# A change to a kernel

A Trainium2 kernel in raw Bass for eight cores. Each change is traced through the code before it is run; then its result is given, and at the end why.

## The inputs

From the reference program:

~~~python
D_MODEL = 1024
BATCH = 1
SEQ = 512
DEPTH = 1
RWKV_HEAD_DIM = 64
RWKV_WIDTH = D_MODEL // 2
RWKV_HEADS = RWKV_WIDTH // RWKV_HEAD_DIM
RWKV_DECAY_LORA = 64
RWKV_AAA_LORA = 64
RWKV_GATE_LORA = 128
RWKV_LN_EPS = 64e-5
HGRN_HEAD_DIM = 128
HGRN_WIDTH = D_MODEL // 2
HGRN_HEADS = HGRN_WIDTH // HGRN_HEAD_DIM
HGRN_VALUE_DIM = HGRN_WIDTH // HGRN_HEADS
HGRN_CHUNK = 64
F_FLOOR = 1e-30
MLA_HEADS = 8
MLA_Q_RANK = D_MODEL // 4
MLA_KV_RANK = D_MODEL // 8
MLA_NOPE_DIM = 64
MLA_ROPE_DIM = 32
MLA_V_DIM = 64
MLA_WIDTH = MLA_HEADS * MLA_V_DIM
MLA_SCALE = (MLA_NOPE_DIM + MLA_ROPE_DIM) ** -0.5
Q_BLOCK = 128
ROPE_THETA = 10000.0
NEG_BIG = -1e30
N_BRANCHES = 3
D_FF = 2816
CONV_WIDTH = 3
NORM_EPS = 1e-6
RW_SIZES = (RWKV_WIDTH, RWKV_WIDTH, RWKV_WIDTH, RWKV_DECAY_LORA, RWKV_AAA_LORA, RWKV_GATE_LORA)
HG_SIZES = (HGRN_WIDTH, HGRN_WIDTH, HGRN_WIDTH, HGRN_WIDTH)
MLA_SIZES = (MLA_Q_RANK, MLA_KV_RANK, MLA_ROPE_DIM)
RW_COLS = sum(RW_SIZES)
~~~

The reference program's inputs, by name, type and shape, before any split over the cores:

~~~text
x: float32 [1, 512, 1024]
c: float32 [1, 1024]
positions: int32 [1, 512]
ada_w: float32 [1, 1024, 6144]
ada_b: float32 [1, 6144]
w_in: float32 [1, 1024, 7328]
rwkv_mu: float32 [1, 1792]
rwkv_w0: float32 [1, 512]
rwkv_w2: float32 [1, 64, 512]
rwkv_a0: float32 [1, 512]
rwkv_a2: float32 [1, 64, 512]
rwkv_g2: float32 [1, 128, 512]
rwkv_k_k: float32 [1, 512]
rwkv_k_a: float32 [1, 512]
rwkv_r_k: float32 [1, 8, 64]
rwkv_ln_w: float32 [1, 512]
rwkv_ln_b: float32 [1, 512]
hgrn_lb: float32 [1, 512]
hgrn_norm_w: float32 [1, 128]
mla_q_norm_w: float32 [1, 256]
mla_w_uq: float32 [1, 256, 768]
mla_kv_norm_w: float32 [1, 128]
mla_w_ukv: float32 [1, 128, 1024]
branch_proj_a: float32 [1, 512, 1024]
branch_proj_b: float32 [1, 512, 1024]
branch_proj_c: float32 [1, 512, 1024]
w_out: float32 [1, 1024, 1024]
ffn_w_up: float32 [1, 1024, 5632]
ffn_conv_w: float32 [1, 3, 5632]
ffn_conv_b: float32 [1, 5632]
ffn_w_down: float32 [1, 2816, 1024]
final_norm_w: float32 [1024]
~~~

## The kernel

This version passes the check below. Parts that the changes do not touch are left out, as marked.

~~~python
from contextlib import ExitStack
import numpy as np
import concourse.bass as bass
from concourse import mybir
F32 = mybir.dt.float32
F32R = mybir.dt.float32r
I32 = mybir.dt.int32
ALU = mybir.AluOpType
ACT = mybir.ActivationFunctionType
AX = mybir.AxisListType
CORES = 8
P = 128
T = 512
D = 1024
KD = D // P
FF = 2816
NF = FF // P
W = P
W0 = T - W
OWN = T // CORES
HALO = 2
ROWS = OWN + HALO
R0 = T - ROWS
RW_TILES = 4
CH = 64
PAIRS = T // P
CHUNKS = T // CH
HG = 4
ML = 8
NOPE, ROPE = 64, 32
# ... lines 31 to 40 left out
def make_constants():
# ... lines 42 to 59 left out
    c["freq"] = np.tile(inv, P // 16)[:, None].astype(np.float32)
# ... lines 61 to 67 left out
    at, off = {}, 0
    for k, v in c.items():
        at[k] = (off, off + v.shape[1])
# ... lines 71 to 147 left out
def trunk(nc, a, out):
    groups, tiles = plan(a)
    ctx = ExitStack()
    with ctx:
# ... lines 152 to 154 left out
        def sem(name):
            if name not in sems:
                sems[name] = ctx.enter_context(nc.semaphore(name))
            return sems[name]
# ... lines 159 to 176 left out
        GATES = sb("gates", [P, 6, T])
        G1 = sb("gate1", [P, D])
        G2 = sb("gate2", [P, D])
        PAD = sb("padded", [P, 4, T])
        arena = sb("arena", [P, 47, T])
        banks = ctx.enter_context(nc.psum_tensor("bank", [P, 8, T], F32))
        ps = [banks[:, b, :] for b in range(8)]
        def cst(name):
            lo, hi = CONST_AT[name]
            return const[:, lo:hi]
# ... lines 187 to 193 left out
        def four(u):
            return arena[:, u, :].rearrange("p (a t) -> p a t", a=4)
# ... lines 196 to 200 left out
        HALO_VALID = small[:, 64:65]
# ... lines 202 to 209 left out
        VALID, VROW = GATES[:, 5, :], arena[0:1, 24, :]
        EARLY = [flat(arena[:, 27 + 4 * i:31 + 4 * i, :]) for i in range(5)]
        K, V, DEC, AA, KK = (arena[:, 4 * i:4 * i + 4, :] for i in range(5))
        R, YV = four(20), four(21)
# ... lines 214 to 217 left out
        LORA, LW = arena[:, 28, :], arena[:, 29, :]
# ... lines 219 to 224 left out
        WY = flat(arena[:, 35:37, :]).rearrange("p (e h g f) -> p e h g f", e=2, h=2, g=2)
        VTK = arena[:, 37, :].rearrange("p (q f) -> p q f", q=PAIRS)
        ar_space = flat(arena[:, 38:41, :])
        AR = [ar_space[:, 640 * i:640 * i + 640] for i in range(2)]
        QT, GL = ar_space[:, 1280:1408], ar_space[:, 1408:1536]
        PP, PINV, BH, KH = (arena[:, i, :] for i in (41, 42, 43, 44))
        KTOK = [arena[:, i, :].rearrange("p (q f) -> p q f", q=PAIRS) for i in (45, 46)]
        SCR = arena[:, 45, :]
        YSQ, BONUS = four(45), four(46)
        GW = arena[:, 17, :]
# ... lines 235 to 247 stand in the diff
        CKV, KR, KRR = arena[:, 4, :], arena[:, 5, :], arena[:, 6, :]
        MSQ = arena[:, 7, 0:2 * W].rearrange("p (k t) -> p k t", k=2)
        CQ_ROOT = arena[:, 7, 2 * W:3 * W]
        MSK, CKV_ROOT = arena[:, 13, :], arena[:, 12, :]
        WUQ, WUK, WUV = arena[:, 8:10, :], arena[:, 10, :], arena[:, 11, :]
        WROPE, WROT = (arena[:, i, :].rearrange("p (k n) -> p k n", k=2) for i in (0, 1))
        ROT = arena[:, 2, :].rearrange("p (w t) -> p w t", w=2)
        SIN, COS, ANG, RED = (PAD[:, i, :] for i in range(4))
# ... lines 256 to 269 left out
        MOD_ORDER = [0, 4, 1, 5, 2, 6, 3, 7]
# ... lines 271 to 325 left out
        def split_part(buf, u, i):
            m0, m1 = tiles[i][3]
            return buf[:, u % 2, 0:KD * (m1 - m0)].rearrange("p (k n) -> p k n", k=KD)
        def freed(i):
            return sem(f"bank_free{i % 2}"), i // 2 + 1
        tile_at = {(t[0], t[1]): i for i, t in enumerate(tiles)}
        STEP = {"f": 1, "i": 1, "ckv": 1, "kr": 1, "gate": 1, "proj": 1, "q": 4, "o": 4, "cq": 4, "ada": 8, "mod": 1}
        DEPTH = {"proj": 4, "mod": 1}
# ... lines 334 to 340 stand in the diff
        LEAD = 5
        unit_pair = {units[u]: units[u - 1] for u in range(1, len(units)) if tiles[units[u]][2] == tiles[units[u - 1]][2]}
        first_step = {}
        for n, (i, k, _) in enumerate(FILL):
# ... lines 345 to 350 left out
        def _(sp):
            rows = [("ada_b", V_ADA, 48), ("rwkv_mu", V_MU, 14), ("rwkv_w0", V_W0, 4), ("rwkv_a0", V_A0, 4),
# ... lines 353 to 355 left out
            def load(g):
                kind, parts, nk, n = groups[g]
                if reuse.get(g):
                    sp.wait_ge(sem(reuse[g][0]), reuse[g][1])
                for src, off, w in parts:
                    sp.dma_start(by_k(g)[:, :, off:off + w], src).then_inc(sem(landed[g][0]), 16)
            early = MOD_ORDER
            for name, r0, n in rows:
                sp.dma_start(vrows[r0:r0 + n, :], a[name].rearrange("(r p) -> r p", p=P)).then_inc(sem("ld_vec"), 16)
            cw = a["ffn_conv_w"].rearrange("(r p) -> r p", p=P)
            sp.dma_start(crow[0:88, 0, :], cw[0:88, :]).then_inc(sem("ld_vec"), 16)
            sp.dma_start(crow[0:44, 1, :], cw[88:132, :]).then_inc(sem("ld_vec"), 16)
            sp.dma_start(crow[44:88, 1, :], a["ffn_conv_b"].rearrange("(r p) -> r p", p=P)).then_inc(sem("ld_vec"), 16)
            sp.dma_start(VROW, a["valid"].rearrange("(o t) -> o t", o=1)).then_inc(sem("ld_valid"), 16)
# ... lines 370 to 375 left out
            for g in early[2:] + list(range(len(MOD_ORDER), len(groups))):
                load(g)
                if g == g_of("rw", 4):
                    sp.wait_ge(sem("mod_row"), 1)
                    sp.dma_start(LW[0:64, :], a["rwkv_w2"][0]).then_inc(sem("ld_lora"), 16)
# ... lines 381 to 396 stand in the diff
                    sp.dma_start(by_head(WUV, NOPE), ukv[:, :, NOPE:P]).then_inc(sem("ld_mla"), 16)
                    for k in range(2):
                        sp.dma_start(by_head(WROPE[:, k, :], ROPE), uq[:, k, :, NOPE:QK]).then_inc(sem("ld_mla"), 16)
                    sp.wait_ge(sem("tile_ready"), tile_at["kr", 0] + 1)
                    sp.dma_start(SMASK, a["score_mask"]).then_inc(sem("ld_smask"), 16)
                    sp.dma_start(XR[0:OWN, :], a["x"][T - OWN:T, :]).then_inc(sem("ld_rows"), 16)
                    sp.dma_start(XR[OWN:ROWS, :], a["x"][R0:T - OWN, :]).then_inc(sem("ld_rows"), 16)
                    sp.dma_start(FIN[0:OWN, :], a["final_norm_w"].partition_broadcast(OWN)).then_inc(sem("ld_rows"), 16)
            for half in range(2):
                sp.wait_ge(sem("result"), half + 1)
                sp.dma_start(out[:, 512 * half:512 * half + 512], XN[0:OWN, 512 * half:512 * half + 512]
                             ).then_inc(sem("stored"), 16)
            sp.wait_ge(sem("stored"), 32)
        @block.gpsimd
        def _(pool):
            for g in range(G_UP):
                for i in (i for i in units if tiles[i][2] == g):
# ... lines 414 to 417 left out
                    pool.wait_ge(sem("w_hi"), u + 1)
                    if u >= 2:
# ... lines 420 to 425 stand in the diff
        @block.tensor
        def _(pe):
# ... lines 428 to 431 left out
            def row_sums(g, o):
                pe.wait_ge(sem(landed[g][0]), landed[g][1])
                for k in range(KD):
# ... lines 435 to 437 left out
            def products(i, k0, k1, o):
# ... lines 439 to 469 left out
                else:
                    rows = {"gate": hrows, "out": YT, "up": H2T}.get(kind)
# ... lines 472 to 484 left out
            def point():
                n = done_steps[point_no[0]]
                point_no[0] += 1
                for i, k0, k1 in FILL[taken[0]:n]:
                    if k0 == 0:
                        bank[0] = tile_bank(i)
                        if tiles[i][0] == "proj":
                            pe.wait_ge(sem(("rw_out", "hg_out", "oc_copied")[tiles[i][1] // 2]), (1, 1, ML)[tiles[i][1] // 2])
                    products(i, k0, k1, bank[0])
                taken[0] = min(n, len(FILL))
# ... lines 495 to 501 left out
            def x_tile(d):
                if d >= 4:
                    pe.wait_ge(sem("xt_copied"), d - 3)
                for t in range(4):
                    if d == 0:
                        pe.wait_ge(sem("x_normed"), t + 1)
                    q = pe.transpose(ps[2 + d % 4][:, P * t:P * (t + 1)], xtok[:, t, P * d:P * (d + 1)], ident)
                q.then_inc(sem("xt_turned"), 1)
            def mod_row(n):
# ... lines 511 to 514 left out
                row_sums(MOD_ORDER[n], ps[n % 2]).then_inc(sem("mod_row"), 1)
            def mod_col(n):
                if n >= 2:
                    pe.wait_ge(sem("mod_read"), n - 1)
                if n == 1:
                    pe.wait_ge(sem("small_read"), 3)
                pe.wait_ge(sem("mod_row_copied"), n + 1)
# ... lines 522 to 530 stand in the diff
            def sum_over_features(src, nk, o):
                for k in range(nk):
                    q = pe.matmul(o, ones, src[:, k, :], start=k == 0, stop=k == nk - 1)
                return q
            def rw_tile(i):
                products(i, 0, KD, tile_bank(i))
# ... lines 537 to 557 left out
            def half_of(x):
                return slice(64 * x, 64 * x + 64)
            for j in range(RW_TILES):
                ar = AR[j % 2]
                pe.wait_ge(sem("rw_hats"), j + 1)
                if j == 0:
                    pe.wait_ge(sem("kk_norm_read"), RW_TILES)
                blocks = [(p, c, slice(CH * (2 * p + c), CH * (2 * p + c) + CH)) for p in range(PAIRS) for c in range(2)]
# ... lines 566 to 569 left out
                for p, c, tok in blocks[-2:]:
                    for w, left in enumerate((BB, KB)):
                        for h in range(2):
                            q = pe.matmul(ps[6 + h][half_of(c), 256 + CH * w:256 + CH * w + CH], left[half_of(h), tok],
                                          ar[half_of(h), T + CH * c:T + CH * c + CH], start=True, stop=True)
                q.then_inc(sem("pairs_done"), 1)
                for p, c, tok in blocks:
                    for w, left in enumerate((BB, KB)):
                        for h in range(2):
# ... lines 579 to 592 stand in the diff
                    q.then_inc(sem("tok_turned"), 1)
                def turn(l):
                    pe.wait_ge(sem("t_added"), 6 * j + l + 1)
# ... lines 596 to 644 left out
                for h in range(2):
                    for g in range(2):
                        for c in range(2):
                            for e in range(2):
                                x = 256 * h + P * g
                                q = pe.matmul(ps[2 + e][half_of(c), x:x + P], TT[half_of(e), h, g, half_of(c)],
                                              AV[half_of(e), c, h, g, :], start=True, stop=True)
# ... lines 652 to 666 stand in the diff
                q.then_inc(sem("q_done"), 1)
                point()
                for c in range(1, CHUNKS - 1):
                    pe.wait_ge(sem("state_ready"), 8 * j + c + 1)
                    for h in range(2):
                        hs = slice(64 * h, 64 * h + 64)
                        q = pe.matmul(ps[2 + h][hs, 0:64], MT[hs, 64 * c:64 * c + 64], YH[hs, 64 * c:64 * c + 64],
# ... lines 674 to 679 left out
                for h in range(2):
                    hs, b = slice(64 * h, 64 * h + 64), ps[4 + h]
                    pe.matmul(b[hs, 0:W], WY[:, 1, h, 1, 64:128], RBK[:, h, 0, :], start=True, stop=False)
                    pe.matmul(b[hs, 0:W], VTK[:, PAIRS - 1, hs], RBK[:, h, 1, :], start=False, stop=True)
                    for c in range(2):
                        ch = CHUNKS - 2 + c
                        q = pe.matmul(b[hs, 64 * c:64 * c + 64], YH[hs, 64 * ch:64 * ch + 64], QT[hs, 64 * c:64 * c + 64],
                                      start=False, stop=True, skip_group_check=True)
                q.then_inc(sem("y_out"), 1)
            pe.wait_ge(sem("y_in"), RW_TILES)
            pe.matmul(ps[2], heads, YV.rearrange("p a t -> p (a t)"), start=True, stop=True).then_inc(sem("stat"), 1)
            pe.matmul(ps[5], heads, R.rearrange("p a t -> p (a t)"), start=True, stop=True).then_inc(sem("bonus_sum"), 1)
            def hgrn_turn(n):
                h = n % HG
                if n == 0:
                    pe.wait_ge(*freed(tile_at["i", HG - 1]))
# ... lines 696 to 702 stand in the diff
                for c in range(chunks):
                    q = pe.transpose(ps[3 + 2 * (n % 2)][:, P * c:P * (c + 1)], src[:, h, P * c:P * (c + 1)], ident)
                q.then_inc(sem("hg_tok_turned"), 1)
            def level(l):
                pe.wait_ge(sem("hg_factors"), l + 1)
                if l >= 3:
                    pe.wait_ge(sem("hg_masked"), l - 1)
                for h in range(HG):
                    if l == 0:
                        q = pe.matmul(ps[4][:, P * h:P * (h + 1)], HKW[:, h, :], HQ[:, h, :], start=True, stop=True)
# ... lines 713 to 732 left out
            pe.wait_ge(sem("hg_tok_copied"), 2 * HG)
# ... lines 734 to 752 left out
            pe.wait_ge(sem("ld_mla"), 6 * 16)
# ... lines 754 to 758 left out
            pe.matmul(ps[5], ones, HSCR.rearrange("p a t -> p (a t)"), start=True, stop=True).then_inc(sem("hg_summed"), 1)
# ... lines 760 to 771 left out
            pe.wait_ge(sem("rope_weights"), 1)
# ... lines 773 to 784 left out
            pe.wait_ge(sem("rope_keys"), ML - 1)
# ... lines 786 to 836 left out
            pe.wait_ge(sem("h2_ready"), KD + 1)
# ... lines 838 to 853 left out
        def _(act):
            steps = [0]
            def link(ins):
                steps[0] += 1
                ins.then_inc(sem("act_chain"), 1)
                act.wait_ge(sem("act_chain"), steps[0])
# ... lines 860 to 878 left out
            def read_out(i):
# ... lines 880 to 893 left out
                elif kind == "gate":
                    q = act.activation(GATES[0:ROWS, arg, :], b[0:ROWS, :], ACT.Sigmoid)
                    act.wait_ge(sem("rw_hats"), RW_TILES if arg < 4 else 1)
# ... lines 897 to 905 left out
            def point():
                for i in range(read_to[0], finished(point_no[0])):
                    read_out(i)
                read_to[0] = finished(point_no[0])
                u = staged[0]
                while u < len(units) and first_step[units[u]] - LEAD <= done_steps[point_no[0]]:
                    u += 1
                stage(u - 1)
                point_no[0] += 1
# ... lines 915 to 925 left out
            act.activation(LAST, col(V_C, 8), ACT.Sigmoid).then_inc(sem("small_read"), 1)
            act.wait_ge(sem("small_set"), 1)
            act.activation(X_ROOT, X_SQ, ACT.Sqrt, bias=EPS, scale=1.0 / D).then_inc(sem("small_read"), 1)
            act.wait_ge(sem("vec_in_psum"), 2)
            act.activation(VALID, ps[7], ACT.Copy).then_inc(sem("small_read"), 1)
            act.wait_ge(sem("small_read"), 3)
            for n in range(9):
# ... lines 933 to 940 left out
                for d in (2 * g % KD, 2 * g % KD + 1):
                    if g < 4:
                        act.wait_ge(sem("mod_read"), n)
                        act.activation(SHIFT[:, d, :], VALID, ACT.Copy, scale=mod[:, d:d + 1]).then_inc(sem("shift_masked"), 1)
# ... lines 945 to 949 left out
            act.activation(small[:, 44:48], small[:, 40:44], ACT.Exp).then_inc(sem("small_read"), 1)
# ... lines 951 to 965 left out
            def decays(j):
                if j == 0:
                    act.wait_ge(sem("log_summed"), RW_TILES)
# ... lines 969 to 976 left out
            for j in range(RW_TILES):
                def token_major(n, bank):
                    act.wait_ge(sem("tok_turned"), 4 * j + n + 2)
                    act.activation((VTK, KTOK[0], KTOK[1])[n], bank.rearrange("p (q f) -> p q f", q=PAIRS), ACT.Copy
                                   ).then_inc(sem("tok_copied"), 1)
# ... lines 982 to 992 stand in the diff
                for l in range(5):
                    if l == 2:
                        act.wait_ge(sem("akv_done"), j + 1)
                        act.activation(AV.rearrange("p c h g f -> p c (h g) f")[:, :, :, CH:P],
                                       banks[:, 6:8, 0:256].rearrange("p c (q f) -> p c q f", q=PAIRS), ACT.Copy).then_inc(sem("akv_copied"), 1)
# ... lines 998 to 1005 left out
                    if l in (2, 3) and j == RW_TILES - 1:
                        act.wait_ge(*freed(tile_at["f", HG - 1]))
                        if l == 2:
                            act.activation(HK, HZ, ACT.Sigmoid, scale=-1.0).then_inc(sem("hg_sig"), 1)
                        else:
                            act.wait_ge(sem("hg_sig"), 1)
                            act.activation(HF, HZ, ACT.Sigmoid).then_inc(sem("hg_sig"), 1)
# ... lines 1013 to 1022 left out
                for h in range(2):
                    hs = slice(64 * h, 64 * h + 64)
                    q = act.activation(YV[hs, j, :], ps[4 + h][hs, 0:W], ACT.Copy)
                q.then_inc(sem("y_in"), 1)
            def hgrn_token_major(n):
                act.wait_ge(sem("hg_tok_turned"), n + 1)
# ... lines 1029 to 1034 stand in the diff
            act.wait_ge(sem("stat"), 2)
            act.activation(YSQ.rearrange("p a t -> p (a t)"), ps[2], ACT.Sqrt, bias=REPS, scale=1.0 / CH
                           ).then_inc(sem("y_rooted"), 1)
            for l in range(1, 8):
# ... lines 1039 to 1043 left out
                if l == 2:
                    act.wait_ge(*freed(tile_at["o", HG - 1]))
                    act.activation(HO, HOG, ACT.Sigmoid).then_inc(sem("hg_og"), 1)
                if l == 4:
                    act.wait_ge(sem("angles"), 1)
                    act.activation(SIN, SIN, ACT.Sin)
                    act.activation(COS, COS, ACT.Sin).then_inc(sem("sines"), 1)
# ... lines 1051 to 1062 left out
            act.activation(HSCR.rearrange("p a t -> p (a t)"), ps[4], ACT.Square).then_inc(sem("hg_squared"), 1)
# ... lines 1064 to 1069 left out
            act.activation(HSCR.rearrange("p a t -> p (a t)"), ps[5], ACT.Sqrt, bias=EPS, scale=1.0 / P).then_inc(sem("hg_rooted"), 1)
# ... lines 1071 to 1078 left out
            act.wait_ge(sem("rope_key"), 1)
            for h in range(POOL_KEYS, ML):
                act.activation(KHD[NOPE:QK, h, :], KHD[NOPE:QK, 0, :], ACT.Copy).then_inc(sem("rope_keys"), 1)
# ... lines 1082 to 1123 left out
            for t in range(UP_TILES):
# ... lines 1125 to 1129 left out
                act.sem_inc(sem(f"bank_free{i % 2}"), 1)
# ... lines 1131 to 1143 left out
        def _(dve):
            steps = [0]
            def link(ins):
                steps[0] += 1
                ins.then_inc(sem("dve_chain"), 1)
                dve.wait_ge(sem("dve_chain"), steps[0])
            mul, add, sub = ALU.mult, ALU.add, ALU.subtract
            read_to, point_no = [N_RW], [0]
            def read_out(i):
                kind, arg, g, _ = tiles[i]
                b = ps[i % 2]
                if kind == "mod":
# ... lines 1156 to 1159 left out
                    else:
                        dve.wait_ge(sem("ld_gate_bias"), 32)
                        dst = (G1 if n < 12 else G2)[:, 256 * (n % 4):256 * (n % 4) + 256]
                        q = dve.tensor_tensor(dst, b[:, 0:256], dst, add)
                    q.then_inc(sem(f"bank_free{i % 2}"), 1)
                elif kind == "proj":
# ... lines 1166 to 1171 left out
                    dve.sem_inc(sem(f"bank_free{i % 2}"), 1)
# ... lines 1173 to 1178 left out
            def point():
                for i in range(read_to[0], finished(point_no[0])):
                    read_out(i)
                read_to[0] = finished(point_no[0])
                point_no[0] += 1
            dve.memset(small[:, 0:1], NORM_EPS)
            dve.memset(small[:, 1:2], RWKV_EPS).then_inc(sem("small_set"), 1)
            dve.wait_ge(sem("small_read"), 1)
            link(dve.memset(condw[:], 0.0))
            dve.tensor_tensor(condw[:, :, 0:1], LAST.unsqueeze(2), col(V_C, 8).unsqueeze(2), mul).then_inc(sem("small_set"), 1)
            dve.wait_ge(sem("small_read"), 2)
# ... lines 1190 to 1194 left out
            def copy_x(d):
                dve.wait_ge(sem("xt_turned"), d + 1)
                dve.tensor_copy(xn[:, d, :], ps[2 + d % 4]).then_inc(sem("xt_copied"), 1)
# ... lines 1198 to 1206 left out
            def h_low(d):
                dve.wait_ge(sem("h_hi"), d + 1)
                dve.tensor_tensor(hlo[:, d, :], xn[:, d, :], hhi[:, d, :].bitcast(F32), sub).then_inc(sem("h_split"), 1)
            def w_low(u):
# ... lines 1211 to 1215 left out
                dve.tensor_tensor(split_part(wlo, u, i), by_k(tiles[i][2])[:, :, m0:m1], split_part(whi, u, i).bitcast(F32), sub
                                  ).then_inc(sem("w_lo_early"), 1)
            def h_value(d):
                dve.wait_ge(sem("mod_read"), MOD_ORDER.index(4 + d // 2) + 1)
                dve.wait_ge(sem("shift_masked"), SHIFT_ORDER.index(d) + 1)
# ... lines 1221 to 1233 stand in the diff
                if n in (3, 5, 7):
                    h_low(n - 3)
                    h_low(n - 2)
            read_mod(MOD_ORDER[7])
# ... lines 1238 to 1242 left out
            dve.wait_ge(sem("h_value"), KD)
            dve.tensor_copy(hwin[:], xn[:, :, W0 - HALO:T]).then_inc(sem("h_window"), 1)
            dve.tensor_tensor(small[:, 40:44], col(V_LB, 4), col(V_LB, 4), sub).then_inc(sem("small_set"), 1)
            dve.wait_ge(sem("small_read"), 4)
# ... lines 1247 to 1253 left out
            def key_norm(j, k):
# ... lines 1255 to 1258 left out
                elif k < 5:
                    part = nrm[:, P * (k - 1):P * k]
# ... lines 1261 to 1282 left out
            for i in range(N_RW):
                kind, x = tiles[i][0], tiles[i][1]
                bk = ps[i % 2]
                dst = LORA if x == 12 else GL if x == 13 else R[:, x, :] if x < 4 else (K, V)[x // 4 - 1][:, x % 4, :]
# ... lines 1287 to 1295 left out
                dve.sem_inc(sem(f"bank_free{i % 2}"), 1)
                dve.sem_inc(sem("rw_mixed"), 1)
# ... lines 1298 to 1301 left out
                if x == 0:
# ... lines 1303 to 1308 left out
                    dve.wait_ge(sem("log_summed"), RW_TILES)
# ... lines 1310 to 1315 left out
            def tildes(j):
                dve.wait_ge(sem("rw_hats"), j + 1)
                if j:
                    dve.wait_ge(sem("tok_turned"), 4 * j)
# ... lines 1320 to 1342 stand in the diff
                    for _ in shape[1:-1]:
                        v = v.unsqueeze(1)
                    return v.broadcast_to(shape)
                square = [P, 2, PAIRS, CH]
                dve.wait_ge(sem("pairs_done"), j + 1)
                link(dve.tensor_tensor(TM, banks[:, 6:8, 0:256].rearrange("p h (q t) -> p h q t", q=PAIRS), over("pair", square), mul))
                dve.tensor_tensor(TM, TM, over("eye64", square), add).then_inc(sem("t_added"), 1)
                dve.wait_ge(sem("abr_done"), j + 1)
                for h in range(2):
                    dve.tensor_tensor(ABR[:, h, :, :, :], ps[2 + h].rearrange("p (w q t) -> p w q t", w=2, q=PAIRS), over("strict", square), mul
# ... lines 1353 to 1359 left out
                for l, n in enumerate((2, 4, 8, 16, 32)):
                    mask = cst("level")[:, 32 * l:32 * l + 32].unsqueeze(1).unsqueeze(1).broadcast_to([P, 2, PAIRS, 32])
                    dve.wait_ge(sem("y_done"), 5 * j + l + 1)
                    dve.tensor_tensor(YM.rearrange("p c h g n -> p c (h g) n"), banks[:, 4:6, 0:128].rearrange("p c (q n) -> p c q n", q=PAIRS),
                                      mask, mul).then_inc(sem("y_masked"), 1)
                    if l == 0:
                        tildes(j)
# ... lines 1367 to 1379 stand in the diff
                if j + 1 < RW_TILES:
                    hats(j + 1)
                else:
                    dve.wait_ge(sem("hg_sig"), 2)
                    for h in range(HG):
# ... lines 1385 to 1391 stand in the diff
                mt = MT.rearrange("p (q c f) -> p q c f", q=PAIRS, c=2)
                nn_ = NN.rearrange("p (q c f) -> p q c f", q=PAIRS, c=2)
                link(dve.tensor_tensor(chunks(MT), cst("eye64").unsqueeze(1).broadcast_to([P, CHUNKS, CH]), last, mul))
                for c in range(2):
                    b = ps[4 + c].rearrange("p (w q f) -> p w q f", w=2, q=PAIRS)
# ... lines 1397 to 1401 left out
                dve.tensor_tensor(QT, ps[6][:, 0:W], AR[j % 2][:, T:T + W], add).then_inc(sem("q_ready"), 1)
                point()
                for c in range(1, CHUNKS - 1):
                    dve.wait_ge(sem("state_step"), 6 * j + c)
                    for h in range(2):
# ... lines 1407 to 1416 stand in the diff
            link(dve.scalar_tensor_tensor(y, ps[2].rearrange("p (a t) -> p a t", a=4), -1.0 / CH, y, mul, add))
            dve.tensor_tensor(YSQ, y, y, mul).then_inc(sem("y_centred"), 1)
            dve.wait_ge(sem("bonus_sum"), 1)
            dve.tensor_tensor(BONUS, ps[5].rearrange("p (a t) -> p a t", a=4), V[:, :, W0:T], mul).then_inc(sem("bonus_ready"), 1)
            def finish(step):
                if step == 0:
                    dve.wait_ge(sem("y_rooted"), 1)
                    link(dve.reciprocal(YSQ, YSQ))
                elif step == 1:
                    link(dve.tensor_tensor(y, y, YSQ, mul))
                    for j in range(RW_TILES):
# ... lines 1428 to 1430 left out
                    link(dve.tensor_tensor(y, y, BONUS, add))
                else:
# ... lines 1433 to 1447 stand in the diff
                n = 2 ** (l - 1)
                k_, q_, f_, s_ = (halves(v, n) for v in (HKW, HQ, HFW, SUFW))
# ... lines 1450 to 1453 left out
                dve.tensor_tensor(halves(KN[l % 2], n)[:, :, 0, :], k_[:, :, 0, :], s_[:, :, 0, :], mul
                                  ).then_inc(sem("hg_factors"), 1)
                shape = [P, HG * W // (2 * n), n]
                link(dve.tensor_tensor(s_[:, :, 0, :], s_[:, :, 0, :], f_[:, :, 1, n - 1:n].broadcast_to(shape), mul))
                link(dve.tensor_tensor(f_[:, :, 1, :], f_[:, :, 1, :], f_[:, :, 0, n - 1:n].broadcast_to(shape), mul))
            def masked(l):
                dve.wait_ge(sem("hg_level"), l + 1)
                if l == 0:
                    dve.tensor_tensor(AT, ps[4].rearrange("p (h t) -> p h t", h=HG),
                                      ident.unsqueeze(1).broadcast_to([P, HG, P]), mul).then_inc(sem("hg_masked"), 1)
# ... lines 1464 to 1466 left out
                mask = consti[:, l - 1, :].unsqueeze(1).broadcast_to([P, HG, 64]).rearrange("p i (b n) -> p i b n", n=n)
                at = AT.rearrange("p h (b w n) -> p h b w n", w=2, n=n)[:, :, :, 1, :]
                dve.copy_predicated(at, mask, ps[7 - l % 2][:, 0:256].rearrange("p (i b n) -> p i b n", i=HG, n=n)
                                    ).then_inc(sem("hg_masked"), 1)
            dve.wait_ge(sem("ld_masks"), 16)
# ... lines 1472 to 1482 stand in the diff
                point()
            dve.tensor_tensor(HQ, HQ, HFW, mul).then_inc(sem("hg_masked"), 1)
# ... lines 1485 to 1494 left out
            link(dve.tensor_scalar(SIN, SIN, cst("rsign"), None, mul))
            q4 = slice(0, ROPE)
            dve.wait_ge(*freed(tile_at["kr", 0]))
# ... lines 1498 to 1510 stand in the diff
            link(dve.reciprocal(HSCR, HSCR))
            link(dve.tensor_tensor(HSCR, HSCR, HO, mul))
            dve.scalar_tensor_tensor(outs[:, 4:8, :], ps[4].rearrange("p (a t) -> p a t", a=4), col(V_HN), HSCR, mul, mul
# ... lines 1514 to 1516 left out
            for w, b, table in ((0, ps[4], COS), (1, ps[5], SIN)):
                q = dve.tensor_tensor(ROT[:, w, :].rearrange("p (j t) -> p j t", j=2), b[:, 0:2 * W].rearrange("p (j t) -> p j t", j=2),
                                      table[:, W0:T].unsqueeze(1).broadcast_to([P, 2, W]), mul)
            link(q)
            by_four = QH.rearrange("p (j i) t -> p i j t", i=4)
            for i in range(4):
                rows = slice(32 * i, 32 * i + 32)
                dve.tensor_tensor(by_four[NOPE:QK, i, :, :], ROT[rows, 0, :].rearrange("p (j t) -> p j t", j=2),
                                  ROT[rows, 1, :].rearrange("p (j t) -> p j t", j=2), add).then_inc(sem("rope_queries"), 1)
            point()
            dve.wait_ge(sem("rope_queries"), 4)
            dve.wait_ge(sem("rope_key"), 1)
# ... lines 1529 to 1531 left out
            dve.sem_inc(sem("arena_free"), 1)
# ... lines 1533 to 1540 left out
            def copy_head(h):
                dve.wait_ge(sem("oc_done"), h + 1)
                rows = slice(64 * (h % 2), 64 * (h % 2) + 64)
                dve.tensor_copy(outs[rows, 8 + h // 2, :], ps[6 + h % 2][rows, 0:W]).then_inc(sem("oc_copied"), 1)
# ... lines 1545 to 1561 left out
            for half in range(2):
# ... lines 1563 to 1566 left out
                dve.sem_inc(sem(f"bank_free{i % 2}"), 1)
# ... lines 1568 to 1580 left out
            dve.wait_ge(sem("h2_value"), KD)
            dve.tensor_scalar(H2T[:, :, 0:HALO], H2T[:, :, 0:HALO], HALO_VALID, None, mul).then_inc(sem("h2_ready"), KD + 1)
            def conv_vector(v, t):
                return v.rearrange("p (s f) -> p s f", s=2)[:, :, 2 * t:2 * t + 2].unsqueeze(3).broadcast_to([P, 2, 2, OWN])
            for t in range(UP_TILES):
# ... lines 1586 to 1594 left out
                dve.sem_inc(sem("conv_read"), 1)
# ... lines 1596 to 1622 left out
def core_masks(core):
    first = T - OWN * (core + 1)
    place = np.arange(T)
    query, key = place[W0:, None], place[None, :]
    seen = (key <= query) & ((key >= first) | (query < first))
    return (place >= first).astype(np.float32), np.where(seen, 0.0, -1e30).astype(np.float32)
def kernel(**inputs):
# ... lines 1630 to 1636 left out
    positions = np.ascontiguousarray(inputs["positions"])[0]
    cores = []
    for core in range(CORES):
# ... lines 1640 to 1651 left out
~~~

## The check

Each version is built for the chip and then run in the instruction-level simulator with its race detector on. The run must end, and the outputs must be finite and agree with the reference within bounds. A version can fail by a data race, a semaphore race, a deadlock, NaN or inf, wrong values, a read of memory that it has not written, or a refusal by the build. The simulator fills memory that was never written with NaN and refuses most reads of bytes that still belong to an earlier tile.

## Change 1, to the kernel above

~~~diff
--- before.py
+++ after.py
@@ -235,13 +235,14 @@
         HZ, HV, HQ, HOG = K, AA, four(16), four(22)
         HF, HK = HZ, DEC
         HFW, HKW, SUFW = four(23), four(24), four(25)
+        HGZ = arena[:, 31, :]
         QC = [arena[:, 26, 256 * i:256 * i + 256] for i in range(2)]
-        KN = [four(27), four(28)]
+        KN = [PAD[:, 2 + i, :].rearrange("p (a t) -> p a t", a=4) for i in range(2)]
         AT = four(29)
         HVT = arena[:, 30:34, :].rearrange("p h (c t) -> p h c t", c=4)
         HKT = flat(arena[:, 34:37, :]).rearrange("p (h c t) -> p h c t", h=HG, c=3)
         HS = four(37)
-        HSCR, ZERO = four(38), arena[:, 39, :]
+        HSCR, ZERO = four(38), HGZ
         HO = four(18)
         SUF = flat(arena[:, 41:44, :]).rearrange("p (h t) -> p h t", h=HG)
         CQ = arena[:, 19, 0:2 * W].rearrange("p (k t) -> p k t", k=2)
@@ -334,7 +335,7 @@
         FILL = [(i, k, k + STEP[t[0]]) for i, t in enumerate(tiles) if t[0] in STEP
                 for k in range(0, DEPTH.get(t[0], KD), STEP[t[0]])]
         N_RW = 2 * 7
-        POINTS = ([1, 2] + [2, 2] * 5 + [2, 2, 4] + [1] * 5) * RW_TILES
+        POINTS = ([3, 2] + [2, 2] * 5 + [2, 2, 2] + [1] * 5) * RW_TILES
         POINTS += [14, 2, 4, 3, 3, 3, 3, 2, 2] + [0, 0, 4, 3] + [2] + [1] * (ML - 1) + [8]
         done_steps = np.cumsum(POINTS).tolist()
         assert sum(POINTS) >= len(FILL), (sum(POINTS), len(FILL))
@@ -381,16 +382,16 @@
                     sp.dma_start(LW[64:128, :], a["rwkv_a2"][0]).then_inc(sem("ld_lora"), 16)
                     sp.dma_start(const[:, 2 * P:], a["const_f"][:, 2 * P:]).then_inc(sem("ld_const"), 16)
                 if g == g_of("rw_window", 2):
+                    sp.dma_start(ANG.bitcast(I32), a["positions"].partition_broadcast(P)).then_inc(sem("ld_pos"), 16)
                     sp.dma_start(consti[:].rearrange("p a b -> p (a b)"), a["const_i"]).then_inc(sem("ld_masks"), 16)
                     b = a["ada_b"].rearrange("(j d) -> j d", d=D)
                     sp.dma_start(G1[:], b[2].partition_broadcast(P)).then_inc(sem("ld_gate_bias"), 16)
                     sp.dma_start(G2[:], b[5].partition_broadcast(P)).then_inc(sem("ld_gate_bias"), 16)
                 if g == g_of("cq", 0):
-                    sp.dma_start(ANG.bitcast(I32), a["positions"].partition_broadcast(P)).then_inc(sem("ld_pos"), 16)
                     sp.wait_ge(sem("rw_hats"), RW_TILES)
                     sp.dma_start(GW, a["rwkv_g2"][0]).then_inc(sem("ld_lora"), 16)
                 if g == g_of("gate", 0) + 1:
-                    sp.wait_ge(sem("hg_tail"), 1)
+                    sp.wait_ge(sem("hg_tail"), HG)
                     for k in range(2):
                         sp.dma_start(by_head(WUQ[:, k, :], NOPE), uq[:, k, :, 0:NOPE]).then_inc(sem("ld_mla"), 16)
                     sp.dma_start(by_head(WUK, NOPE), ukv[:, :, 0:NOPE]).then_inc(sem("ld_mla"), 16)
@@ -420,6 +421,14 @@
                         pool.wait_ge(sem("tile_ready"), units[u - 2] + 1)
                     pool.tensor_tensor(split_part(wlo, u, i), by_k(g)[:, :, m0:m1], split_part(whi, u, i).bitcast(F32),
                                        ALU.subtract).then_inc(sem("w_lo"), 1)
+            pool.wait_ge(sem("ld_mla"), 6 * 16)
+            for k in range(2):
+                wr = WROPE[:, k, :].rearrange("p (h n) -> p h n", n=ROPE)
+                wx = WROT[:, k, :].rearrange("p (h n) -> p h n", n=ROPE)
+                pool.tensor_copy(wx[:, :, 0:16], wr[:, :, 16:32])
+                q = pool.tensor_copy(wx[:, :, 16:32], wr[:, :, 0:16])
+            q.then_inc(sem("rope_weights"), 1)
+            pool.wait_ge(sem("rope_weights"), 1)
             pool.wait_ge(sem("rope_key"), 1)
             for h in range(1, POOL_KEYS):
                 pool.tensor_copy(KHD[NOPE:QK, h, :], KHD[NOPE:QK, 0, :]).then_inc(sem("rope_keys"), 1)
@@ -522,9 +531,10 @@
                 for m in range(2):
                     q = pe.matmul(ps[6 + n % 2][:, m:m + 1], sums[:, n % 2, P * m:P * (m + 1)], ones[:, 0:1], start=True, stop=True)
                 q.then_inc(sem("mod_col"), 1)
+            for d in range(KD):
+                x_tile(d)
             for n in range(8):
                 mod_row(n)
-                x_tile(n)
                 if n:
                     mod_col(n - 1)
             mod_col(7)
@@ -579,14 +589,14 @@
                             q = pe.matmul(ps[2 + h][half_of(c), 256 * w + CH * p:256 * w + CH * p + CH], left[half_of(h), tok],
                                           ar[half_of(h), tok], start=True, stop=True)
                 q.then_inc(sem("abr_done"), 1)
+                point()
                 if j:
                     pe.wait_ge(sem("y_in"), j)
-                for p, c, tok in blocks:
+                for p, c, tok in sorted(blocks, key=lambda b: b[1]):
                     for h in range(2):
                         o = ps[4 + h][half_of(p % 2), P * c + CH * (p // 2):P * c + CH * (p // 2) + CH]
                         q = pe.matmul(o, ar[half_of(h), tok], cst("eye64")[half_of(h), :], start=True, stop=True)
                 q.then_inc(sem("tok_turned"), 1)
-                point()
                 def token_major(n, src, bank):
                     for p in range(PAIRS):
                         q = pe.transpose(bank[:, P * p:P * (p + 1)], src[:, P * p:P * (p + 1)], ident)
@@ -652,15 +662,19 @@
                 q.then_inc(sem("wy_done"), 1)
                 point()
                 pe.wait_ge(sem("wy_copied"), 2 * j + 2)
-                for h in range(2):
-                    for p in range(PAIRS):
-                        for c in range(2):
-                            rows, hs, b = half_of(c), half_of(h), ps[4 + c]
-                            w, y2 = WY[rows, p % 2, h, p // 2, 0:64], WY[rows, p % 2, h, p // 2, 64:128]
-                            pe.matmul(b[hs, 64 * p:64 * p + 64], w, KTOK[0][rows, p, hs], start=True, stop=True)
-                            o = b[hs, 256 + 64 * p:320 + 64 * p]
-                            pe.matmul(o, KTOK[0][rows, p, hs], y2, start=True, stop=False)
-                            q = pe.matmul(o, KTOK[1][rows, p, hs], VTK[rows, p, hs], start=False, stop=True)
+                for p in range(PAIRS):
+                    for part in range(3):
+                        for h in range(2):
+                            for c in range(2):
+                                rows, hs, b = half_of(c), half_of(h), ps[4 + c]
+                                w, y2 = WY[rows, p % 2, h, p // 2, 0:64], WY[rows, p % 2, h, p // 2, 64:128]
+                                o = b[hs, 256 + 64 * p:320 + 64 * p]
+                                if part == 0:
+                                    pe.matmul(b[hs, 64 * p:64 * p + 64], w, KTOK[0][rows, p, hs], start=True, stop=True)
+                                elif part == 1:
+                                    pe.matmul(o, KTOK[0][rows, p, hs], y2, start=True, stop=False)
+                                else:
+                                    q = pe.matmul(o, KTOK[1][rows, p, hs], VTK[rows, p, hs], start=False, stop=True)
                 q.then_inc(sem("mn_done"), 1)
                 for h in range(2):
                     q = pe.matmul(ps[6][64 * h:64 * h + 64, 0:W], WY[:, 1, h, 1, 0:64], RBK[:, h, 0, :], start=True, stop=True)
@@ -696,7 +710,7 @@
                 if n == 1:
                     pe.wait_ge(sem("bonus_ready"), 1)
                 if n == HG:
-                    pe.wait_ge(sem("hg_tail"), 1)
+                    pe.wait_ge(sem("hg_tail"), HG)
                 if n >= 2:
                     pe.wait_ge(sem("hg_tok_copied"), n - 1)
                 src, chunks = (HV, 4) if n < HG else (SUF, 3)
@@ -982,11 +996,11 @@
                 def turned(l):
                     act.wait_ge(sem("t_turned"), 6 * j + l + 1)
                     act.activation(flat(TT.rearrange("p h g t -> p (h g) t")), ps[2], ACT.Copy).then_inc(sem("t_copied"), 1)
+                point()
                 act.wait_ge(sem("tok_turned"), 4 * j + 1)
                 for h in range(2):
                     q = act.activation(AV[:, :, h, :, 0:CH], ps[4 + h][:, 0:256].rearrange("p (c g f) -> p c g f", c=2, g=2), ACT.Copy)
                 q.then_inc(sem("tok_copied"), 1)
-                point()
                 turned(0)
                 token_major(0, ps[3])
                 point()
@@ -1029,6 +1043,7 @@
                 h, src = n % HG, ps[3 + 2 * (n % 2)]
                 dst, src = (HVT[:, h, :, :], src) if n < HG else (HKT[:, h, :, :], src[:, 0:3 * P])
                 act.activation(dst, src.rearrange("p (c t) -> p c t", t=P), ACT.Copy).then_inc(sem("hg_tok_copied"), 1)
+            act.wait_ge(sem("hg_tail"), HG)
             hgrn_token_major(0)
             point()
             point()
@@ -1221,13 +1236,13 @@
                 dve.wait_ge(sem("xt_copied"), d + 1)
                 dve.scalar_tensor_tensor(xn[:, d, :], xn[:, d, :], mod[:, 8 + d:9 + d], SHIFT[:, d, :], mul, add
                                          ).then_inc(sem("h_value"), 1)
-            for n, g in enumerate(MOD_ORDER):
-                copy_x(n)
+            for d in range(KD):
+                copy_x(d)
+            dve.wait_ge(sem("small_read"), 3)
+            dve.tensor_copy(HALO_VALID, VALID[:, R0 + HALO - 1:R0 + HALO])
+            for n in range(8):
                 if n:
                     read_mod(MOD_ORDER[n - 1])
-                if n == 1:
-                    dve.wait_ge(sem("small_read"), 3)
-                    dve.tensor_copy(HALO_VALID, VALID[:, R0 + HALO - 1:R0 + HALO])
                 if n in (2, 4, 6):
                     h_value(n - 2)
                     h_value(n - 1)
@@ -1320,23 +1335,35 @@
                 link(dve.tensor_copy(LAST.unsqueeze(2), chunks(PP)[:, :, CH - 1:CH]))
                 dve.tensor_tensor(chunks(BH), chunks(BB), last, mul)
                 dve.tensor_tensor(chunks(KH), chunks(KB), last, mul).then_inc(sem("rw_tildes"), 1)
-            def rotary_angles():
-                dve.wait_ge(sem("ld_pos"), 16)
+            def rotary_angles(k):
                 magic, c1, c2 = 12582912.0, 6.28125, 0.0019350051879882812
                 c3 = 2 * np.pi - c1 - c2
-                link(dve.tensor_copy(RED, ANG.bitcast(I32)))
-                link(dve.tensor_scalar(ANG, RED, cst("freq"), None, mul))
-                for dst, quarter in ((SIN, 0.0), (COS, 0.25)):
-                    link(dve.tensor_scalar(RED, ANG, float(1 / (2 * np.pi)), quarter, mul, add))
-                    link(dve.tensor_scalar(RED, RED, magic, None, add))
-                    link(dve.tensor_scalar(RED, RED, magic, None, sub))
-                    link(dve.scalar_tensor_tensor(dst, RED, -c1, ANG, mul, add))
-                    link(dve.scalar_tensor_tensor(dst, RED, -c2, dst, mul, add))
-                    link(dve.scalar_tensor_tensor(dst, RED, -float(c3), dst, mul, add))
-                    if quarter:
+                if k == 0:
+                    dve.wait_ge(sem("ld_pos"), 16)
+                    link(dve.tensor_copy(RED, ANG.bitcast(I32)))
+                elif k == 1:
+                    link(dve.tensor_scalar(ANG, RED, cst("freq"), None, mul))
+                else:
+                    dst, quarter = ((SIN, 0.0), (COS, 0.25))[(k - 2) // 8]
+                    step = (k - 2) % 8
+                    if step == 0:
+                        link(dve.tensor_scalar(RED, ANG, float(1 / (2 * np.pi)), quarter, mul, add))
+                    elif step == 1:
+                        link(dve.tensor_scalar(RED, RED, magic, None, add))
+                    elif step == 2:
+                        link(dve.tensor_scalar(RED, RED, magic, None, sub))
+                    elif step == 3:
+                        link(dve.scalar_tensor_tensor(dst, RED, -c1, ANG, mul, add))
+                    elif step == 4:
+                        link(dve.scalar_tensor_tensor(dst, RED, -c2, dst, mul, add))
+                    elif step == 5:
+                        link(dve.scalar_tensor_tensor(dst, RED, -float(c3), dst, mul, add))
+                    elif step == 6 and quarter:
                         link(dve.tensor_scalar(dst, dst, float(np.pi / 2), None, add))
-                    link(dve.tensor_scalar(dst, dst, 3.1415925, -3.1415925, ALU.min, ALU.max))
-                dve.sem_inc(sem("angles"), 1)
+                    elif step == 7:
+                        link(dve.tensor_scalar(dst, dst, 3.1415925, -3.1415925, ALU.min, ALU.max))
+                        if quarter:
+                            dve.sem_inc(sem("angles"), 1)
             for j in range(RW_TILES):
                 def over(name, shape, part=slice(0, P)):
                     v = cst(name)[part]
@@ -1367,13 +1394,19 @@
                     elif j + 1 < RW_TILES:
                         key_norm(j + 1, 2 * l - 2)
                         key_norm(j + 1, 2 * l - 1)
+                    else:
+                        rotary_angles(4 * l - 2)
+                        rotary_angles(4 * l - 1)
                     point()
                     dve.wait_ge(sem("ty_done"), 5 * j + l + 1)
                     first = TM.rearrange("p h (g e) (b w n) -> p e (h g) b w n", e=2, w=2, n=n)[:, :, :, :, 0, :]
                     for e in range(2):
                         q = dve.tensor_tensor(first[:, e], first[:, e], ps[4 + e][:, 128:256].rearrange("p (x b n) -> p x b n", x=4, n=n), add)
                     q.then_inc(sem("t_added"), 1)
-                    if l == 4 and j + 1 < RW_TILES:
+                    if j + 1 == RW_TILES:
+                        rotary_angles(4 * l)
+                        rotary_angles(4 * l + 1)
+                    elif l == 4:
                         key_norm(j + 1, 8)
                         key_norm(j + 1, 9)
                     point()
@@ -1385,7 +1418,16 @@
                         dve.tensor_scalar(HF[:, h, :], HF[:, h, :], OMLB[:, h:h + 1], LBV[:, h:h + 1], mul, add)
                         q = dve.tensor_scalar(HK[:, h, :], HK[:, h, :], OMLB[:, h:h + 1], None, mul)
                     link(q)
-                    dve.tensor_scalar(HF, HF, 1e-30, None, ALU.max).then_inc(sem("hg_bounded"), 1)
+                    link(dve.tensor_scalar(HF, HF, 1e-30, None, ALU.max))
+                    dve.tensor_copy(HFW, HF[:, :, W0:T])
+                    dve.tensor_copy(HKW, HK[:, :, W0:T])
+                    dve.memset(KN[0], 0.0)
+                    dve.memset(KN[1], 0.0)
+                    dve.memset(ZERO, 0.0)
+                    dve.memset(SUF[:, :, W0 - 1:W0], 1.0)
+                    dve.memset(SUFW, 1.0).then_inc(sem("hg_factors"), 1)
+                    dve.wait_ge(sem("hg_factors"), 1)
+                    dve.wait_ge(sem("tok_turned"), 4 * RW_TILES)
                 point()
                 point()
                 dve.wait_ge(sem("mn_done"), j + 1)
@@ -1407,10 +1449,12 @@
                         hs = slice(64 * h, 64 * h + 64)
                         q = dve.tensor_tensor(YH[hs, 64 * c + 64:64 * c + 128], ps[2 + h][hs, 0:64], NN[hs, 64 * c:64 * c + 64], add)
                     q.then_inc(sem("state_ready"), 1)
+                    if j + 1 == RW_TILES and c < HG + 1:
+                        h = c - 1
+                        link(dve.tensor_tensor_scan(SUF[:, h, W0 - 2::-1], HF[:, h, W0 - 1:0:-1], ZERO[:, 0:W0 - 1], 1.0, mul, add))
+                        dve.tensor_tensor(SUF[:, h, :], SUF[:, h, :], HK[:, h, 0:W0], mul).then_inc(sem("hg_tail"), 1)
                     if c < CHUNKS - 2:
                         point()
-                if j == 3:
-                    rotary_angles()
                 dve.wait_ge(sem("y_out"), j + 1)
             y = YV
             dve.wait_ge(sem("stat"), 1)
@@ -1433,15 +1477,6 @@
                     dve.wait_ge(sem("g_out"), 1)
                     dve.tensor_tensor(outs[:, 0:4, :], y, ps[2].rearrange("p (a t) -> p a t", a=4), mul).then_inc(sem("rw_out"), 1)
             point()
-            dve.wait_ge(sem("hg_bounded"), 1)
-            dve.tensor_copy(HFW, HF[:, :, W0:T])
-            dve.tensor_copy(HKW, HK[:, :, W0:T])
-            dve.memset(KN[0], 0.0)
-            dve.memset(KN[1], 0.0)
-            dve.memset(ZERO, 0.0)
-            dve.memset(SUF[:, :, W0 - 1:W0], 1.0)
-            dve.memset(SUFW, 1.0).then_inc(sem("hg_factors"), 1)
-            dve.wait_ge(sem("hg_factors"), 1)
             def halves(v, n):
                 return v.rearrange("p h (b w n) -> p (h b) w n", w=2, n=n)
             def factors(l):
@@ -1472,11 +1507,6 @@
             for l in range(8):
                 if l < 7:
                     factors(l + 1)
-                if l == 0:
-                    for h in range(HG):
-                        q = dve.tensor_tensor_scan(SUF[:, h, W0 - 2::-1], HF[:, h, W0 - 1:0:-1], ZERO[:, 0:W0 - 1], 1.0, mul, add)
-                    link(q)
-                    dve.tensor_tensor(SUF, SUF, HK[:, :, 0:W0], mul).then_inc(sem("hg_tail"), 1)
                 if l in (2, 3, 4):
                     finish(l - 2)
                 masked(l)
@@ -1498,13 +1528,6 @@
             dve.tensor_tensor(KR[q4, :], KR[q4, :], COS[q4, :], mul)
             link(dve.tensor_tensor(KRR[q4, :], KRR[q4, :], SIN[q4, :], mul))
             dve.tensor_tensor(KHD[NOPE:QK, 0, :], KR[q4, :], KRR[q4, :], add).then_inc(sem("rope_key"), 1)
-            dve.wait_ge(sem("ld_mla"), 6 * 16)
-            for k in range(2):
-                wr = WROPE[:, k, :].rearrange("p (h n) -> p h n", n=ROPE)
-                wx = WROT[:, k, :].rearrange("p (h n) -> p h n", n=ROPE)
-                dve.tensor_copy(wx[:, :, 0:16], wr[:, :, 16:32])
-                q = dve.tensor_copy(wx[:, :, 16:32], wr[:, :, 0:16])
-            q.then_inc(sem("rope_weights"), 1)
             dve.wait_ge(sem("hg_og"), 1)
             link(dve.tensor_tensor(HO, HO, HOG, mul))
             dve.wait_ge(sem("hg_rooted"), 1)
~~~

### Trace

1. The hunks in order.
 - Aliases: `KN` moves from slots 27, 28 to `PAD[:, 2]`, `PAD[:, 3]` (the bytes of `ANG`, `RED`). `ZERO` moves from slot 39 to slot 31.
 - `POINTS`: the first entry goes 1→3 and the thirteenth 4→2.
 - SP: the positions DMA moves from the `cq` group to `rw_window` 2. The weight wait becomes `hg_tail >= HG`.
 - Pool: it now builds `WROT` and increments `rope_weights`.
 - PE: all `x_tile` first; first `point()` before the `y_in` wait; sorted blocks; M/N matmuls reordered by part; `hg_tail >= HG`.
 - ACT: one point moves, and there is a new `hg_tail` wait.
 - DVE: x copies first; `rotary_angles(k)` in pieces; HGRN setup and scans inside j = 3; `hg_bounded` and the old blocks removed.

2. Does the fill schedule keep its total? Before: 1+2+20+8+5 = 36 per j. After: 3+2+20+6+5 = 36. The total over four tiles stays 144, so the assert is unchanged. PE and ACT both put their first point ahead of the `tok_turned` work. PE fills banks 0 and 1 there, while `y_in` guards banks 4 and 5. The three steps of one early point cannot finish two 8-step tiles, so the point does not need a bank freed by a later one. No cycle appears.

3. Can the new x order stall? `x_tile(4)` waits `xt_copied >= 1` and reuses bank 2; `x_tile(7)` waits 4 and reuses bank 5. DVE runs `copy_x(0..7)` with waits 1..8, before any `read_mod`. PE needs nothing from `mod_read` before these tiles. DVE then waits `small_read >= 3`; ACT's three increments depend on `small_set` and `vec_in_psum`, neither of which comes from the moved loop. `mod_col(1)` still waits `small_read >= 3` before touching bank 7. `read_mod` runs for orders 0..6 at n = 1..7 and then 7, with `h_value` after it as before.

4. Are the sorted token matmuls safe between row tiles? Rows are `half_of(h)` and the bank is `ps[4 + h]`. Row tile 0 therefore stays in bank 4 and row tile 1 in bank 5. Each product has start and stop set, so an altered order over disjoint outputs leaves the values alone.

5. The M/N order needs the has-written rule. For p = 0, part 0 writes columns 0:64 of (bank 4+c, half h). Part 1 opens columns 256:320 with `start=True`. Part 2 adds with `start=False`. Between parts 1 and 2 of (h=0, c=0) come (0,1), (1,0), (1,1): the other bank, or the other 64 partitions. The Trainium skill's PSUM page says a first matmul clears bits over its bank and the quadrants written, so none of these clears the open group. At p = 1 the next start comes after part 2 closes; p = 3 is alike. Row tile c is tied to bank 4+c, so two row tiles never share a bank.

6. Do the angle pieces all run once, in order? At j = 3:
 - l = 0 takes the `tildes` branch, then k = 0, 1.
 - l = 1 gives 2, 3, then 4, 5.
 - l = 2 gives 6..9 and l = 3 gives 10..13.
 - l = 4 gives 14, 15, then 16, 17.
 
 That is eighteen pieces. SIN takes 2..9 and COS 10..17; k = 16 adds pi/2; k = 17 clamps and increments `angles`. Every operation is linked. The key norms for l == 4 are kept for j < 3 by the `elif`.

7. `KN` now lies on ANG and RED. Their last reads are k = 13 (ANG) and k = 15 (RED), both linked before the memsets. SIN and COS occupy the other two PAD slots. No printed later line reads ANG or RED.

8. Is the positions DMA too early? It writes `PAD[:, 2]` while the last RWKV weights are loading. `dve.wait_ge(sem("ld_pos"), 16)` orders the reader. Whether an RWKV step used `PAD[:, 2]` earlier lies in lines left out. No printed RWKV line touches `PAD[:, 2]`, so nothing shown establishes a conflict; this remains a real risk.

9. Slot 31 is also `HVT[:, 1]`. ACT writes HVT in `hgrn_token_major(1)`, now behind `act.wait_ge(sem("hg_tail"), HG)`. The fourth increment comes after all four linked scans have read ZERO, so that overlap is ordered. Any earlier RWKV owners of slots 31 and 23 to 25 are in omitted lines.

10. `SUF` covers slots 41 to 43, and 43 is `BH`. The memset touches flat columns 383, 767, 1151 and 1535; the last two are BH columns 127 and 511. It stands before `dve.wait_ge(sem("tok_turned"), 4 * RW_TILES)`. Can PE still be transposing BH? DVE has passed `ty_done >= 20` and `hg_sig >= 2`. Matmuls complete in order, so a transpose issued before level 4's product is finished. The position of that transpose is left out; ACT's level loop is where its copies could fit. The full scans come after the wait, so only the memset depends on that placement.

11. The scans: at j = 3, c = 1..6 and `c < HG + 1` admits c = 1..4, so h = 0..3. Each scan spans columns 382 down to 0, reads HF 383 down to 1 (383 elements each) and 383 zeros. Column 383 holds 1 from the memset. The link precedes the multiply by HK. `hg_tail` reaches 4, which the three changed waits need, and DVE's remaining state steps need none of them. The HF clamp is linked before the HFW copy and the scans.

12. Weights into slots 0 and 8 to 11 wait for `hg_tail >= 4`. HF and HK are fully read by then, and their windows were copied earlier. The loading of these weights is released earlier than before.

13. Pool reads WROPE after `ld_mla >= 96`: two WUQ, one WUK, one WUV and two WROPE transfers make 6×16. WROT is SBUF, legal for Pool. Its copies write disjoint slices, and PE waits `rope_weights`. Is there a loop with `rope_key`? DVE's KR work does not wait for Pool's `rope_weights` copies. Pool's unit loop already preceded the `rope_keys` work. The unit list is left out, but no printed unit wait leads back to `rope_weights`.

14. The one printed wait on `hg_bounded` went with its increment. `hg_factors` still reaches 1 before `factors(1)`, with the wait kept.

15. Weighing: printed orders close on every recomputed sequence. The riskiest new accesses are the SUF memset over BH and the early ANG DMA, both resting partly on omitted lines. For the memset, the waits on `ty_done` and `hg_sig` are the closing lines if the BH transposes lie in the level loop. A race there would be the alternative. The forecast is that the version will pass, with moderate confidence.

Verdict before the run: it passes the check (chance of passing: 62 in 100).

### Result

The version passed the check. It also gave the right result on a Trainium2 chip.

## Why change 1 passed

A near version failed with a data race:

~~~text
RaceCondition: Serialization hazard (Pool instruction with Q7 core 4 reading SBUF partitions 64-79 then Pool instruction with Q7 core 0 reading SBUF partitions 64-79): the earlier instruction is Pool instruction #27 and engine Pool is only synchronized with Pool instructions through #23 when the current instruction issues; two Q7 cores both reading, or both writing, the same 16 SBUF partitions at the same time can corrupt data and hang the Pool engine (seen on trn2 hardware). Make the Pool engine wait for the earlier instruction's completion before it issues the current one.
Earlier instruction:
[cut]
~~~

From that version to this one:

~~~diff
--- before.py
+++ after.py
@@ -429,4 +429,5 @@
                 q = pool.tensor_copy(wx[:, :, 16:32], wr[:, :, 0:16])
             q.then_inc(sem("rope_weights"), 1)
+            pool.wait_ge(sem("rope_weights"), 1)
             pool.wait_ge(sem("rope_key"), 1)
             for h in range(1, POOL_KEYS):
~~~

The place most exposed is the new Pool block. Its four `tensor_copy` calls on `wr` and `wx` cover all 128 partitions from partition 0, so Q7 core 4 serves partitions 64-79. The next Pool copy, `pool.tensor_copy(KHD[NOPE:QK, h, :], KHD[NOPE:QK, 0, :])`, starts at partition 64, so core 0 serves those same partitions.

The GPSIMD page says consecutive Pool instructions are no barrier between cores. The rule that two cores must not both read, or both write, the same 16 partitions at once comes from the message.

`pool.wait_ge(sem("rope_weights"), 1)` keeps them apart: the increment rides on the last copy, `q`. Each core works through Pool instructions in turn, so completion of the last copy covers the three before it.

The near version lacks only that wait. Its message names core 4, then core 0, on partitions 64-79, with Pool synchronised only through #23. Instruction #27 is likely `q`. The remaining `pool.wait_ge(sem("rope_key"), 1)` does not help, because the printed DVE code before `rope_key` waits for no Pool copy. The old DVE block made these copies off Pool, so the hazard arrives with the move.

The trace in hindsight. The forecast was right, but no step reached the deciding line. Step 13 looked at the Pool block and stopped at "Its copies write disjoint slices, and PE waits rope_weights"; it never tested Pool against its own next copies, whose start partition is 64 and not 0, nor named Pool's own wait.

Step 1 is false where it says "the thirteenth 4→2": the list has 2 + 10 entries before `[2, 2, 4]`, so the altered entry is the fifteenth. The sum of 36 in step 2 stands.

Steps 8, 9 and 10 rested on left-out lines. The pass settles for the checker the doubts about the early `ANG` load, slots 23 to 25 and 31, and the `SUF` memset over `BH`; the chip run shows a right result only.

To carry over. When copies move onto Pool beside Pool instructions with a different start partition, check for a Pool wait on the earlier copy's completion, since the same partitions then belong to different Q7 cores.
